# Two-layer transformer forward pass with two attention kinds and feed-forward blocks

A Trainium2 kernel in raw Bass, and a series of changes to it. Each change is traced through the code, then its result is given.

The kernel keeps the residual `res` in SBUF and streams weights through four `raw` slots loaded by the sync engine. The scalar engine copies each slab to `w_hi`, the vector engine writes the remainder to `w_lo`, and `pe` multiplies the high parts of transposed activations with both, and the low parts with `w_hi`, into the `acc` banks. Activations reach `xT`, `xqT` and `hid` by transposes through `tr[0]` and `tr[1]`, whose high part the scalar engine writes and whose low part the vector engine writes. Crossings between engines are ordered by counting semaphores, among them `raw_loaded`, `hi_ready`, `lo_ready` and `slab_done` for weights, `turned`, `turned_hi` and `turned_lo` for transposes, and `acc_free` for the accumulators. The pool engine builds constants and turns the sums of squares into `rstd`.

## The inputs

The reference program's inputs, by name, type and shape:

~~~text
x: float32 [1, 256, 2048]
attn_norm: float32 [2, 2048]
ffn_norm: float32 [2, 2048]
a_w_in: float32 [1, 2048, 6160]
a_b_f: float32 [1, 16]
a_w_out: float32 [1, 2048, 2048]
kv_norm: float32 [2048]
w_kv: float32 [2048, 4096]
b_w_q: float32 [1, 2048, 2048]
b_w_out: float32 [1, 2048, 2048]
ffn_w_gate: float32 [2, 2048, 5632]
ffn_w_up: float32 [2, 2048, 5632]
ffn_w_down: float32 [2, 5632, 2048]
final_norm: float32 [2048]
~~~

## The kernel

This version passes the check below. Parts that the changes do not touch are left out, as marked.

~~~python
from contextlib import ExitStack
import concourse.bass as bass
from concourse import mybir
F32 = mybir.dt.float32
F32R = mybir.dt.float32r
BF16 = mybir.dt.bfloat16
ALU = mybir.AluOpType
ACT = mybir.ActivationFunctionType
AX_X = mybir.AxisListType.X
P = 128
COLS = 512
KT = 4
RAW = 4
SPLIT = 2
AHEAD = 2
HEADS_G = 4
MASKED = -1e30
EPS = 1e-6
def build(nc, x, attn_norm, ffn_norm, a_w_in, a_b_f, a_w_out, kv_norm, w_kv, b_w_q, b_w_out,
          ffn_w_gate, ffn_w_up, ffn_w_down, final_norm, out):
    _, S, D = x.shape
    NH = a_b_f.shape[1]
    DH = D // NH
    FF = ffn_w_gate.shape[2]
    T = S // P
    KD = D // P
    KF = FF // P
    SCALE = float(DH) ** -0.5
    assert (S, DH, COLS) == (2 * P, P, HEADS_G * DH) and D == 4 * COLS and attn_norm.shape[0] == 2
    NG = NH // HEADS_G
    KG = KD // KT
    NF = FF // COLS
    ND = D // COLS
    DOWN = [KT] * 2 + [3] * 4 + [KT] * 6
    assert sum(DOWN) == KF and len(DOWN) % RAW == 0 and KG % RAW == 0
    QKV_STEPS = 3 * KG
    STEPS = NG * QKV_STEPS + ND * KG + NF * 2 * KG + ND * len(DOWN)
    BLOCKS = 3 * NG + ND + 2 * NF + ND
# ... lines 39 to 41 left out
    OUT_ORDER = [(0, 0), (0, 1), (0, 2), (1, 0), (1, 1), (1, 2), (0, 3), (1, 3)] + \
                [(b, k) for b in range(2, ND) for k in range(KG)]
    TJ_OUT = [ND, 2 * ND + NF + ND + KG]
    TJ_FFN = [TJ_OUT[0] + ND, TJ_OUT[1] + ND]
    TJ_DOWN = TJ_FFN[0] + NF
    TJ_Q = TJ_DOWN + ND
    assert TJ_Q + KG == TJ_OUT[1]
    FIRST_STAGE = 2 * KG + 1
    def stages(step):
        todo = []
        for stage in (3, 2, 1, 0):
            for back in (0, 1):
                j = step + back * QKV_STEPS - FIRST_STAGE - stage
                if 0 <= j < HEADS_G:
                    todo.append((stage, j, back))
        return todo
    with ExitStack() as ctx:
        def sb(name, shape, dt, where=None):
            return (where or ctx).enter_context(nc.sbuf_tensor(name, shape, dt))
        def sem(name):
            return ctx.enter_context(nc.semaphore(name))
        res = sb("res", [P, T, D], F32)
        with ExitStack() as last:
            final_gain = sb("final_gain", [P, D], F32, last)
        xT = sb("xT", [P, KD, 2, S], F32R)
        raw = sb("raw", [P, RAW, KT, COLS], F32)
        w_hi = sb("w_hi", [P, SPLIT, KT, COLS], F32R)
        w_lo = sb("w_lo", [P, SPLIT, KT, COLS], F32R)
        mix = sb("mix", [P, T, COLS], F32)
        ident = sb("ident", [P, P], F32)
        ident_b = sb("ident_b", [P, P], BF16)
        mask_q = sb("mask_q", [P, P], BF16)
# ... lines 74 to 76 left out
        neg_ones = sb("neg_ones", [P, P], F32)
        gains = sb("gains", [P, 5, KD], F32)
        sums = sb("sums", [P, 5, T, ND], F32)
        ssq = sb("ssq", [P, 5, T], F32)
# ... lines 81 to 85 left out
        row_sum = sb("row_sum", [P, T], F32)
        row_inv = sb("row_inv", [P, T], F32)
        with ExitStack() as region:
            oT = sb("oT", [P, NH, 2, S], F32R, region)
            kn = sb("kn", [P, T, COLS], F32, region)
            vn = sb("vn", [P, T, COLS], F32, region)
            qkT = sb("qkT", [P, 2, S], F32, region)
            work0 = sb("work0", [P, 3 * P], F32, region)
            work1 = sb("work1", [P, 3 * P], F32, region)
            probsT = sb("probsT", [P, 3 * P], F32, region)
            with ExitStack() as fox:
                neg_c = sb("neg_c", [P, NH, S], F32, fox)
                attn_rows = sb("attn_rows", [2 * KD, P], F32, fox)
                gain_rows = sb("gain_rows", [3 * KD, P], F32, fox)
                f_raw = sb("f_raw", [P, KD, NH], F32, fox)
                f_w = sb("f_w", [P, KD, 2, NH], F32R, fox)
                f_bias = sb("f_bias", [P, NH], F32, fox)
                f_part = sb("f_part", [P, T, NH], F32, fox)
                f_logit = sb("f_logit", [P, T, NH], F32, fox)
                f_abs = sb("f_abs", [P, T, NH], F32, fox)
                f_exp = sb("f_exp", [P, T, NH], F32, fox)
                f_log1p = sb("f_log1p", [P, T, NH], F32, fox)
                log_f = sb("log_f", [P, T, NH], F32, fox)
                c_tok = sb("c_tok", [P, T, NH], F32, fox)
                c_row = sb("c_row", [NH, S], F32, fox)
            with ExitStack() as stick:
                xqT = sb("xqT", [P, KD, 2, S], F32R, stick)
        hid = sb("hid", [P, KF, 2, S], F32R)
        c_dram = nc.dram_tensor("c_rows", [NH, S], F32, kind="Internal").ap()
        acc = [[ctx.enter_context(nc.psum_tensor(f"acc{a}{t}", [P, COLS], F32)) for t in range(T)]
               for a in range(2)]
        tr = [ctx.enter_context(nc.psum_tensor(f"tr{a}", [P, COLS], F32)) for a in range(2)]
        ps_s = ctx.enter_context(nc.psum_tensor("ps_s", [P, COLS], F32))
        ps_o = ctx.enter_context(nc.psum_tensor("ps_o", [P, COLS], F32))
        ps_z = [ps_s, tr[1]]
        x_loaded = [sem(f"x_loaded{b}") for b in range(ND)]
        attn_loaded = sem("attn_loaded")
        gains_loaded = sem("gains_loaded")
        f_loaded = sem("f_loaded")
        bias_loaded = sem("bias_loaded")
        ident_cleared = sem("ident_cleared")
        ident_ready = sem("ident_ready")
        consts_cleared = sem("consts_cleared")
        consts_ready = sem("consts_ready")
        gain_loaded = sem("gain_loaded")
        gained = sem("gained")
        gains_turned = sem("gains_turned")
        gains_ready = sem("gains_ready")
        raw_loaded = [sem(f"raw_loaded{i}") for i in range(RAW)]
        hi_ready = sem("hi_ready")
# ... lines 136 to 173 left out
        def tiles(w):
            return w.rearrange("(k p) n -> p k n", p=P)
        x_t = x[0].rearrange("(t p) d -> p t d", p=P)
        out_t = out[0].rearrange("(t p) d -> p t d", p=P)
        win_t = tiles(a_w_in[0])
        wkv_t = tiles(w_kv)
        wq_t = tiles(b_w_q[0])
# ... lines 181 to 184 left out
        QKV_KINDS = ["qkv", "kqv"]
        def qkv_source(layer, kind):
            if layer == 0:
                return win_t, "qkv".index(kind) * D
            return (wq_t, 0) if kind == "q" else (wkv_t, "kv".index(kind) * D)
        ATTN, FFN, KV = (0, 1), (2, 3), 4
        def cols(i):
            return slice(i * COLS, (i + 1) * COLS)
        def of(i, n=COLS):
            return bass.ds(i * n, n)
        block = ctx.enter_context(nc.Block())
        @block.sync
        def _(sp):
            def load(s, slot, src, kts):
                if not (isinstance(s, int) and s < RAW):
                    sp.wait_ge(lo_ready, s - RAW + 1)
                sp.dma_start(raw[:, slot % RAW, 0:kts, :], src).then_inc(raw_loaded[slot % RAW], 16)
            def load_x(b):
                sp.dma_start(res[:, :, cols(b)], x_t[:, :, cols(b)]).then_inc(x_loaded[b], 16)
            load_x(0)
            load_x(1)
            def qkv_group(layer, g):
                for step in range(QKV_STEPS):
                    if isinstance(g, int) and layer == 0 and step in (1, 2):
                        load_x(step + 1)
                    src, at = qkv_source(layer, QKV_KINDS[layer][step // KG])
                    k0 = step % KG * KT
                    load(layer * STEPS + g * QKV_STEPS + step, step,
                         src[:, k0:k0 + KT, bass.ds(g * COLS + at, COLS)], KT)
            def ffn_block(layer, j):
                for step in range(2 * KG):
                    src = (gate_t, up_t)[step // KG][layer]
                    k0 = step % KG * KT
                    load(layer * STEPS + at_ffn + j * 2 * KG + step, step,
                         src[:, k0:k0 + KT, of(j)], KT)
            def down_block(layer, b):
                k0 = 0
                for step, kts in enumerate(DOWN):
                    load(layer * STEPS + at_down + b * len(DOWN) + step, step,
                         down_t[layer][:, k0:k0 + kts, of(b)], kts)
                    k0 += kts
            for layer in range(2):
# ... lines 227 to 234 left out
                if layer == 1:
                    sp.wait_ge(slab_done, STEPS + at_down)
                    sp.dma_start(final_gain[:, :], final_norm.partition_broadcast(P)).then_inc(gain_loaded, 16)
                with sp.Fori(1, ND) as b:
                    down_block(layer, b)
# ... lines 240 to 244 left out
        def _(pool):
            pool.memset(ident[:], 0.0).then_inc(ident_cleared, 1)
            pool.wait_ge(ident_cleared, 1)
            pool.affine_select(out=ident[:], in_=ident[:], compare_op=ALU.not_equal, fill=1.0, base=0,
                               pattern=[[-1, P]], channel_multiplier=1).then_inc(ident_ready, 1)
            pool.memset(ident_b[:], 0.0).then_inc(consts_cleared, 1)
# ... lines 251 to 257 left out
            def select(t, compare, fill, base, row, col):
                pool.affine_select(out=t[:], in_=t[:], compare_op=compare, fill=fill, base=base,
                                   pattern=[[col, P]], channel_multiplier=row).then_inc(consts_ready, 1)
# ... lines 261 to 265 left out
            def norm(n):
                for b in range(1, ND):
                    pool.wait_ge(squares_ready, (n * ND + b + 1) * T)
                    if b > 1:
                        pool.wait_ge(pool_step, ND * n + b - 1)
                    left = sums[:, n, :, 0] if b == 1 else ssq[:, n, :]
                    pool.tensor_tensor(ssq[:, n, :], left, sums[:, n, :, b], ALU.add).then_inc(pool_step, 1)
                pool.wait_ge(pool_step, ND * n + ND - 1)
                pool.tensor_scalar(meansq[:, n, :], ssq[:, n, :], 1.0 / D, EPS, ALU.mult, ALU.add)\
                    .then_inc(pool_step, 1)
                pool.wait_ge(pool_step, ND * n + ND)
                pool.tensor_tensor(rstd[:, n, :], meansq[:, n, :], neg_half[:], ALU.pow).then_inc(rstd_ready, 1)
# ... lines 278 to 281 left out
            pool.dma_start(neg_c[:, :, :].rearrange("p h s -> p (h s)"),
                           c_dram.rearrange("h s -> (h s)").partition_broadcast(P)).then_inc(neg_c_loaded, 16)
            for n in range(1, 5):
                norm(n)
        @block.scalar
        def _(act):
            def split_hi(s, slot, kts=KT):
                act.wait_ge(raw_loaded[slot % RAW], raw_uses(s, slot))
                if not (isinstance(s, int) and s < SPLIT):
                    act.wait_ge(slab_done, s - SPLIT + 1)
                act.activation(w_hi[:, slot % SPLIT, 0:kts, :], raw[:, slot % RAW, 0:kts, :], ACT.Copy)\
                    .then_inc(hi_ready, 1)
            def raw_uses(s, slot):
                return 16 // RAW * (s - slot % RAW) + 16
            def turn_hi(n, dst, k0, gain=None):
                for a in range(2):
                    act.wait_ge(turned, 2 * n + a + 1)
                    if gain is None:
                        last = act.activation(dst[:, bass.ds(k0 + 2 * a, 2), 0, :],
                                              tr[a][:, :].rearrange("p (k s) -> p k s", k=2), ACT.Copy)
                    else:
                        for i in range(2):
                            last = act.activation(dst[:, k0 + 2 * a + i, 0, :], tr[a][:, of(i, S)],
                                                  ACT.Copy, scale=gains[:, gain, bass.ds(k0 + 2 * a + i, 1)])
                    last.then_inc(turned_hi, 1)
            def squares(n, b):
                for t in range(T):
                    act.activation((ps_o, ps_s)[t][:, :], res[:, t, of(b)], ACT.Square,
                                   accum_out=sums[:, n, t, bass.ds(b, 1)]).then_inc(squares_ready, 1)
            def stage(layer, number, j, g):
                n = layer * NH + g * HEADS_G + j
                if number == 0:
                    act.wait_ge(qk_turned, n + 1)
                    act.activation(qkT[:, :, :].rearrange("p a s -> p (a s)"), tr[0][:, :], ACT.Copy)\
                        .then_inc(qk_copied, 1)
                elif number == 1 and layer == 0:
# ... lines 318 to 329 left out
                elif number == 2:
                    act.wait_ge(probs_turned, n + 1)
                    if layer == 0:
                        act.activation(probsT[:, :], tr[1][:, 0:3 * P], ACT.Copy).then_inc(probsT_ready, 1)
                    else:
                        act.activation(probsT[:, :], ps_z[j % 2][:, 0:3 * P], ACT.Exp).then_inc(probsT_ready, 1)
                elif number == 3:
                    act.wait_ge(head_summed, n + 1)
                    act.activation(oT[:, g * HEADS_G + j, 0, :], ps_o[:, 0:S], ACT.Copy).then_inc(head_hi, 1)
            def await_down(layer, b):
                act.wait_ge(acc_free, 2 * (layer * BLOCKS + BLOCKS - ND + b + 1))
                act.wait_ge(squares_ready, ((2 + 2 * layer) * ND + b) * T)
            def down_residual(layer, b):
                squares(2 + 2 * layer, b)
                if layer == 0:
                    for t in range(T):
                        copy = act.activation(mix[:, t, :], res[:, t, of(b)], ACT.Copy)
                    copy.then_inc(res_copied, 1)
            act.dma_start(attn_rows[:, :], attn_norm.rearrange("a (k p) -> (a k) p", p=P)).then_inc(attn_loaded, 16)
            act.preload_act_table_set("natural_log_exp_and_others")
            act.dma_start(gain_rows[0:2 * KD, :], ffn_norm.rearrange("a (k p) -> (a k) p", p=P)).then_inc(gains_loaded, 16)
            act.dma_start(gain_rows[2 * KD:3 * KD, :], kv_norm.rearrange("(k p) -> k p", p=P)).then_inc(gains_loaded, 16)
            act.dma_start(f_raw[:, :, :], win_t[:, :, 3 * D:3 * D + NH]).then_inc(f_loaded, 16)
            act.dma_start(f_bias[:, :], a_b_f[0].partition_broadcast(P)).then_inc(bias_loaded, 16)
            act.wait_ge(gains_turned, 1)
            act.activation(gains[:, 0:2, :].rearrange("p a k -> p (a k)"), tr[0][:, 0:2 * KD], ACT.Copy)\
                .then_inc(gains_ready, 1)
            act.wait_ge(gains_ready, 1)
            turn_hi(0, xT, 0, ATTN[0])
            split_hi(0, 0)
            turn_hi(1, xT, KT, ATTN[0])
            split_hi(1, 1)
            act.wait_ge(f_loaded, 16)
            act.activation(f_w[:, :, 0, :], f_raw[:, :, :], ACT.Copy).then_inc(f_split_hi, 1)
            act.wait_ge(gains_turned, 2)
            act.activation(gains[:, 2:5, :].rearrange("p a k -> p (a k)"), ps_o[:, 0:3 * KD], ACT.Copy)\
                .then_inc(gains_ready, 1)
            def qkv_group(layer, g, first):
                for step in range(QKV_STEPS):
                    s = layer * STEPS + g * QKV_STEPS + step
                    if first and layer == 1 and step == 0:
                        await_down(0, ND - 1)
                    split_hi(s + AHEAD, step + AHEAD)
                    if first and layer == 1 and step == 0:
                        down_residual(0, ND - 1)
                    if first and layer == 0 and step < 2:
                        turn_hi(2 + step, xT, (2 + step) * KT, ATTN[0])
                    if first and layer == 0 and 1 <= step <= 2:
                        for b in (2 * step - 2, 2 * step - 1):
                            for t in range(T):
                                if b + t > 0:
                                    act.wait_ge(squares_ready, b * T + t)
                                act.activation(ps_o[:, :], res[:, t, cols(b)], ACT.Square,
                                               accum_out=sums[:, 0, t, b:b + 1]).then_inc(squares_ready, 1)
                    if first and layer == 1 and step == 1:
                        turn_hi(TJ_DOWN + ND - 1, xT, (ND - 1) * KT, KV)
                    if first and layer == 1 and 2 <= step < 2 + KG:
                        turn_hi(TJ_Q + step - 2, xqT, (step - 2) * KT, ATTN[1])
                    if first and layer == 0 and step == KG:
                        act.wait_ge(f_step, 2)
                        act.activation(f_abs[:, :, :], f_logit[:, :, :], ACT.Abs).then_inc(f_act, 1)
                        act.wait_ge(f_act, 1)
                        act.activation(f_exp[:, :, :], f_abs[:, :, :], ACT.Exp, scale=-1.0).then_inc(f_act, 1)
                        act.wait_ge(f_act, 2)
                        act.activation(f_log1p[:, :, :], f_exp[:, :, :], ACT.Ln, bias=1.0).then_inc(f_act, 1)
                    for number, j, back in stages(step):
                        if not (first and back):
                            stage(layer, number, j, g - back)
            for layer in range(2):
# ... lines 399 to 403 left out
                for i, (b, k) in enumerate(OUT_ORDER):
# ... lines 405 to 409 left out
                    if k == KG - 1:
                        act.wait_ge(acc_free, 2 * (layer * BLOCKS + 3 * NG + b + 1))
                        act.wait_ge(squares_ready, ((1 + 2 * layer) * ND + b) * T)
                        squares(1 + 2 * layer, b)
                    turn = OUT_TURNS.get(i)
                    if turn is not None:
                        turn_hi(TJ_OUT[layer] + turn, xT, turn * KT, FFN[layer])
                def ffn_block(j, first):
                    for step in range(2 * KG):
# ... lines 419 to 431 left out
                        if step == 1:
                            if first:
                                turn_hi(TJ_OUT[layer] + ND - 1, xT, (ND - 1) * KT, FFN[layer])
                            else:
                                turn_hi(TJ_FFN[layer] + j - 1, hid, (j - 1) * KT)
                ffn_block(0, True)
                with act.Fori(1, NF) as j:
# ... lines 439 to 463 left out
        def _(dve):
            def split_lo(s, slot, kts=KT):
                dve.wait_ge(hi_ready, s + 1)
                dve.tensor_tensor(w_lo[:, slot % SPLIT, 0:kts, :], raw[:, slot % RAW, 0:kts, :],
                                  w_hi[:, slot % SPLIT, 0:kts, :].bitcast(F32), ALU.subtract)\
                    .then_inc(lo_ready, 1)
            def turn_lo(n, dst, k0, gain=None):
                for a in range(2):
                    dve.wait_ge(turned_hi, 2 * n + a + 1)
                    if gain is None:
                        last = dve.tensor_tensor(dst[:, bass.ds(k0 + 2 * a, 2), 1, :],
                                                 tr[a][:, :].rearrange("p (k s) -> p k s", k=2),
                                                 dst[:, bass.ds(k0 + 2 * a, 2), 0, :].bitcast(F32), ALU.subtract)
                    else:
                        for i in range(2):
                            k = k0 + 2 * a + i
                            last = dve.scalar_tensor_tensor(
                                out=dst[:, k, 1, :], in0=tr[a][:, of(i, S)], scalar=gains[:, gain, bass.ds(k, 1)],
                                in1=dst[:, k, 0, :].bitcast(F32), op0=ALU.mult, op1=ALU.subtract)
                    last.then_inc(turned_lo, 1)
            def tile_summed(t, blk, s):
                if t == 0:
                    dve.wait_ge(acc0_ready, blk + 1)
                else:
                    dve.wait_ge(slab_done, s + 1)
            def take_qkv(layer, kind, blk, s, bank):
                for t in range(T):
                    tile_summed(t, blk, s)
                    dst = {"q": mix, "k": kn, "v": vn}[kind]
                    dve.tensor_scalar(dst[:, t, :], bank[t][:, :], rstd[:, 2 * layer, t:t + 1],
                                      SCALE if kind == "q" else None, ALU.mult,
                                      *([ALU.mult] if kind == "q" else [])).then_inc(acc_free, 1)
            def take_residual(b, blk, s, bank):
                for t in range(T):
                    tile_summed(t, blk, s)
                    dve.tensor_tensor(res[:, t, of(b)], res[:, t, of(b)], bank[t][:, :], ALU.add)\
                        .then_inc(acc_free, 1)
            def apply_gain(b):
                dve.wait_ge(squares_ready, (4 * ND + b + 1) * T)
                dve.wait_ge(gain_loaded, 16)
                for t in range(T):
                    dve.tensor_tensor(res[:, t, of(b)], res[:, t, of(b)], final_gain[:, of(b)], ALU.mult)\
                        .then_inc(gained, 1)
            def early(layer, number, j, g):
                n = layer * NH + g * HEADS_G + j
                h = g * HEADS_G + j
                if number == 1 and layer == 0:
                    dve.wait_ge(scored, n + 1)
                    for t, (a, b) in enumerate(((0, P), (P, 3 * P))):
                        last = dve.scalar_tensor_tensor(
                            out=work0[:, a:b], in0=ps_s[:, a:b], scalar=c_tok[:, t, bass.ds(h, 1)],
                            in1=neg_c[:, h, 0:b - a], op0=ALU.add, op1=ALU.add)
                    last.then_inc(shifted, 1)
                    dve.wait_ge(shifted, n + 1)
                    for t, (a, b) in enumerate(((0, P), (P, 3 * P))):
                        last = dve.tensor_reduce(row_max[:, t:t + 1], work0[:, a:b], AX_X, ALU.max)
                    last.then_inc(max_found, 1)
                    dve.wait_ge(max_found, n + 1)
                    dve.tensor_scalar(neg_max[:, :], row_max[:, :], -1.0, None, ALU.mult)\
                        .then_inc(max_negated, 1)
            def late(layer, number, j, g):
# ... lines 525 to 531 left out
                    last.then_inc(probs_ready, 1)
                elif number == 1:
                    dve.wait_ge(log_ready, n - NH + 1)
                    dve.scalar_tensor_tensor(out=work1[:, :], in0=ps_z[j % 2][:, 0:3 * P], scalar=0.0,
                                             in1=work0[:, :], op0=ALU.max, op1=ALU.add).then_inc(probs_ready, 1)
                elif number == 3:
                    dve.wait_ge(head_hi, n + 1)
                    dve.tensor_tensor(oT[:, g * HEADS_G + j, 1, :], ps_o[:, 0:S],
                                      oT[:, g * HEADS_G + j, 0, :].bitcast(F32), ALU.subtract)\
                        .then_inc(head_ready, 1)
            dve.wait_ge(gains_ready, 1)
            turn_lo(0, xT, 0, ATTN[0])
            split_lo(0, 0)
            turn_lo(1, xT, KT, ATTN[0])
            split_lo(1, 1)
            dve.wait_ge(f_split_hi, 1)
            dve.tensor_tensor(f_w[:, :, 1, :], f_raw[:, :, :], f_w[:, :, 0, :].bitcast(F32), ALU.subtract)\
                .then_inc(f_split_lo, 1)
            def qkv_group(layer, g, first):
                for step in range(QKV_STEPS):
                    s = layer * STEPS + g * QKV_STEPS + step
                    which = step // KG
                    if step % KG == KG - 1:
                        if first and step == KG - 1:
                            dve.wait_ge(rstd_ready, 1 + 2 * layer)
                        take_qkv(layer, QKV_KINDS[layer][which], layer * BLOCKS + 3 * g + which, s,
                                 acc[(which + layer) % 2])
                    if first and layer == 0 and step == KG:
                        dve.wait_ge(f_summed, 1)
                        dve.wait_ge(bias_loaded, 16)
                        for part, dst, add in ((0, f_part, None), (1, f_logit, f_part)):
                            if part == 1:
                                dve.wait_ge(f_step, 1)
                            for t in range(T):
                                at = (2 * t + part) * NH
                                mine = dve.scalar_tensor_tensor(
                                    out=dst[:, t, :], in0=ps_s[:, at:at + NH], scalar=rstd[:, 0, t:t + 1],
                                    in1=f_bias[:, :] if add is None else add[:, t, :],
                                    op0=ALU.mult, op1=ALU.add)
                            mine.then_inc(f_step, 1)
                    if first and layer == 0 and step == KG + 2:
                        dve.wait_ge(c_summed, 1)
                        dve.tensor_scalar(c_tok[:, :, :].rearrange("p t h -> p (t h)"), ps_s[:, 0:T * NH],
                                          -1.0, None, ALU.mult).then_inc(c_copied, 1)
                        dve.tensor_copy(c_row[:, :], ps_o[0:NH, 0:S]).then_inc(c_copied, 1)
                    if first and layer == 0 and step == FIRST_STAGE + 1:
                        dve.wait_ge(neg_c_loaded, 16)
                        dve.wait_ge(c_copied, 2)
                    todo = [(number, j, back) for number, j, back in stages(step) if not (first and back)]
                    for number, j, back in todo:
                        early(layer, number, j, g - back)
                    split_lo(s + AHEAD, step + AHEAD)
                    if first and layer == 0 and step < 2:
                        turn_lo(2 + step, xT, (2 + step) * KT, ATTN[0])
                    if first and layer == 1 and step == 1:
                        turn_lo(TJ_DOWN + ND - 1, xT, (ND - 1) * KT, KV)
                    if first and layer == 1 and 2 <= step < 2 + KG:
                        turn_lo(TJ_Q + step - 2, xqT, (step - 2) * KT, ATTN[1])
                    if first and layer == 0 and step == KG:
                        dve.wait_ge(f_act, 3)
                        dve.scalar_tensor_tensor(out=log_f[:, :, :], in0=f_logit[:, :, :], scalar=0.0,
                                                 in1=f_log1p[:, :, :], op0=ALU.min, op1=ALU.subtract)\
                            .then_inc(f_step, 1)
                    for number, j, back in todo:
                        late(layer, number, j, g - back)
            for layer in range(2):
# ... lines 598 to 600 left out
                for i, (b, k) in enumerate(OUT_ORDER):
# ... lines 602 to 608 left out
                    for number, j in todo:
                        late(layer, number, j, NG - 1)
                    turn = OUT_TURNS.get(i)
                    if turn is not None:
                        turn_lo(TJ_OUT[layer] + turn, xT, turn * KT, FFN[layer])
                def ffn_block(j, first):
                    for step in range(2 * KG):
# ... lines 616 to 635 left out
                        if step == 1:
                            if first:
                                turn_lo(TJ_OUT[layer] + ND - 1, xT, (ND - 1) * KT, FFN[layer])
                            else:
                                turn_lo(TJ_FFN[layer] + j - 1, hid, (j - 1) * KT)
                ffn_block(0, True)
                with dve.Fori(1, NF) as j:
                    ffn_block(j, False)
                def down_block(b, first=False, last=False):
                    for step in range(len(DOWN)):
# ... lines 646 to 651 left out
                        if step == 1 and first:
                            turn_lo(TJ_FFN[layer] + NF - 1, hid, (NF - 1) * KT)
                        elif step == 1 and layer == 0:
                            turn_lo(TJ_DOWN + b - 1, xT, (b - 1) * KT, KV)
# ... lines 656 to 673 left out
        def _(pe):
            def slab(s, slot, kts, stat, k0, bank, first, last, blk, back=2, gates=None):
                pe.wait_ge(lo_ready, s + 1)
                for t in range(T):
                    if first and not (isinstance(blk, int) and blk < back):
                        pe.wait_ge(acc_free, 2 * (blk - back) + t + 1)
                    for k in range(kts):
                        for part, w in ((0, w_hi), (0, w_lo), (1, w_hi)):
                            mm = pe.matmul(bank[t][:, :], stat[:, k0 + k, part, t * P:(t + 1) * P],
                                           w[:, slot % SPLIT, k, :],
                                           start=(first and k == 0 and part == 0 and w is w_hi),
                                           stop=(last and k == kts - 1 and part == 1))
                            if gates is not None and w is w_hi:
                                kt, at = gates * KT + k, 2 * t * NH
                                gate = pe.matmul(ps_s[:, at:at + (2 - part) * NH],
                                                 xT[:, kt, part, t * P:(t + 1) * P],
                                                 f_w[:, kt, 0:2 - part, :].rearrange("p a h -> p (a h)"),
                                                 start=(kt == 0 and t == 0 and part == 0),
                                                 stop=(kt == KD - 1 and t == T - 1 and part == 1),
                                                 skip_group_check=True)
                    if t == 0 and last:
                        mm.then_inc(acc0_ready, 1)
                mm.then_inc(slab_done, 1)
                if gates == KG - 1:
                    gate.then_inc(f_summed, 1)
            def turn(n, src, b):
                for a in range(2):
                    if n_past_first(n):
                        pe.wait_ge(turned_lo, 2 * n + a - 1)
                    for i in range(2):
                        for t in range(T):
                            mm = pe.transpose(tr[a][:, i * S + t * P:i * S + (t + 1) * P],
                                              src(t, b, 2 * a + i), ident[:, :])
                    mm.then_inc(turned, 1)
            def n_past_first(n):
                return not (isinstance(n, int) and n == 0)
            def from_res(t, b, i):
                return res[:, t, b * COLS + i * P:b * COLS + (i + 1) * P]
            def from_mix(t, b, i):
                return mix[:, t, i * P:(i + 1) * P]
            def stage(layer, number, j, g):
                n = layer * NH + g * HEADS_G + j
                head = slice(j * DH, (j + 1) * DH)
                if number == 0:
                    if j == 0:
                        pe.wait_ge(acc_free, 2 * (layer * BLOCKS + 3 * g + 2))
                    for a, src in enumerate((mix, kn)):
                        for t in range(T):
                            mm = pe.transpose(tr[0][:, a * S + t * P:a * S + (t + 1) * P],
                                              src[:, t, head], ident[:, :])
                    mm.then_inc(qk_turned, 1)
                elif number == 1 and layer == 0:
# ... lines 726 to 743 left out
                elif number == 2 and layer == 0:
                    pe.wait_ge(probs_ready, n + 1)
                    for i in range(3):
                        mm = pe.transpose(tr[1][:, i * P:(i + 1) * P], work1[:, i * P:(i + 1) * P], ident[:, :])
                    mm.then_inc(probs_turned, 1)
                elif number == 2:
# ... lines 750 to 756 left out
                                   skip_group_check=True)
                    mm.then_inc(probs_turned, 1)
                else:
                    if j == 0:
                        pe.wait_ge(acc_free, 2 * (layer * BLOCKS + 3 * g + 3))
                    if not (isinstance(n, int) and n == 0):
                        pe.wait_ge(head_ready, n)
                    pe.wait_ge(probsT_ready, n + 1)
                    pe.matmul(ps_o[:, 0:S], vn[:, 0, head], probsT[:, 0:S], start=True, stop=False)
                    mm = pe.matmul(ps_o[:, P:S], vn[:, 1, head], probsT[:, S:S + P], start=False, stop=True)
                    mm.then_inc(head_summed, 1)
            pe.wait_ge(ident_ready, 1)
            pe.wait_ge(attn_loaded, 16)
            pe.transpose(tr[0][:, 0:2 * KD], attn_rows[:, :], ident[0:2 * KD, 0:2 * KD]).then_inc(gains_turned, 1)
            pe.wait_ge(gains_ready, 1)
            for b in range(2):
                pe.wait_ge(x_loaded[b], 16)
                turn(b, from_res, b)
            pe.wait_ge(gains_loaded, 16 * 2)
            pe.transpose(ps_o[:, 0:3 * KD], gain_rows[:, :], ident[0:3 * KD, 0:3 * KD]).then_inc(gains_turned, 1)
            def qkv_group(layer, g, first):
                for step in range(QKV_STEPS):
                    s = layer * STEPS + g * QKV_STEPS + step
                    which, k = divmod(step, KG)
                    kind = QKV_KINDS[layer][which]
                    stat = xqT if layer == 1 and kind == "q" else xT
                    if first and which == 0:
                        pe.wait_ge(turned_lo, 2 * ((TJ_DOWN if layer else 0) + k + 1))
                    if first and stat is xqT:
                        pe.wait_ge(turned_lo, 2 * (TJ_Q + k + 1))
                    slab(s, step, KT, stat, k * KT, acc[(which + layer) % 2], k == 0, k == KG - 1,
                         layer * BLOCKS + 3 * g + which, 1 if which == 0 and not first else 2,
                         step - 1 if first and layer == 0 and 1 <= step <= KG else None)
                    if first and layer == 0 and step < 2:
                        pe.wait_ge(x_loaded[2 + step], 16)
                        turn(2 + step, from_res, 2 + step)
                    if first and layer == 0 and step == 0:
                        pe.wait_ge(f_split_lo, 1)
                    if first and layer == 1 and step == 1:
                        pe.wait_ge(acc_free, 2 * BLOCKS)
                        turn(TJ_DOWN + ND - 1, from_res, ND - 1)
                    if first and layer == 1 and 2 <= step < 2 + KG:
                        turn(TJ_Q + step - 2, from_res, step - 2)
                    if first and layer == 0 and step == KG + 2:
                        pe.wait_ge(consts_ready, 5)
                        pe.wait_ge(f_step, 3)
                        pe.matmul(ps_s[:, 0:NH], neg_prefix[:, :], log_f[:, 0, :], start=True, stop=True)
                        pe.matmul(ps_s[:, NH:2 * NH], neg_ones[:, :], log_f[:, 0, :], start=True, stop=False)
                        pe.matmul(ps_s[:, NH:2 * NH], neg_prefix[:, :], log_f[:, 1, :], start=False, stop=True)
                        pe.matmul(ps_o[0:NH, 0:P], log_f[:, 0, :], neg_prefix[:, :], start=True, stop=True)
                        pe.matmul(ps_o[0:NH, P:S], log_f[:, 0, :], neg_ones[:, :], start=True, stop=False)
                        mm = pe.matmul(ps_o[0:NH, P:S], log_f[:, 1, :], neg_prefix[:, :], start=False, stop=True)
                        mm.then_inc(c_summed, 1)
                    if first and layer == 0 and step == FIRST_STAGE:
                        pe.wait_ge(c_copied, 2)
                    for number, j, back in stages(step):
                        if not (first and back):
                            stage(layer, number, j, g - back)
            for layer in range(2):
# ... lines 816 to 818 left out
                for i, (b, k) in enumerate(OUT_ORDER):
# ... lines 820 to 826 left out
                    if t is not None:
                        pe.wait_ge(acc_free, 2 * (layer * BLOCKS + 3 * NG + t + 1))
                        turn(TJ_OUT[layer] + t, from_res, t)
                def ffn_block(j, first):
                    for step in range(2 * KG):
                        which, k = divmod(step, KG)
                        blk = layer * BLOCKS + 3 * NG + ND + 2 * j
                        if first and which == 0:
                            pe.wait_ge(turned_lo, 2 * (TJ_OUT[layer] + k + 1))
                        slab(layer * STEPS + at_ffn + j * 2 * KG + step, step, KT, xT, k * KT,
                             acc[(1 + which + layer) % 2], k == 0, k == KG - 1, blk + which)
                        if step == 1:
                            pe.wait_ge(acc_free, 2 * blk)
                            if first:
                                turn(TJ_OUT[layer] + ND - 1, from_res, ND - 1)
                            else:
                                turn(TJ_FFN[layer] + j - 1, from_mix, 0)
                ffn_block(0, True)
                with pe.Fori(1, NF) as j:
                    ffn_block(j, False)
                def down_block(b, first=False):
                    k0 = 0
                    blk = layer * BLOCKS + BLOCKS - ND + b
                    for step, kts in enumerate(DOWN):
# ... lines 851 to 856 left out
                        if step == 1 and first:
                            pe.wait_ge(acc_free, 2 * blk)
                            turn(TJ_FFN[layer] + NF - 1, from_mix, 0)
                        elif step == 1 and layer == 0:
                            pe.wait_ge(res_copied, b)
# ... lines 862 to 865 left out
OUT_TURNS = {8: 0, 9: 1, 13: 2}
_INS = ["x", "attn_norm", "ffn_norm", "a_w_in", "a_b_f", "a_w_out", "kv_norm", "w_kv", "b_w_q", "b_w_out",
        "ffn_w_gate", "ffn_w_up", "ffn_w_down", "final_norm"]
def kernel(**inputs):
# ... lines 870 to 875 left out
    for name in _INS:
        a = _np.ascontiguousarray(inputs[name])
        arrays[f"in_{name}_dram"] = a
        args.append(nc.dram_tensor(f"in_{name}_dram", a.shape, _mybir.dt.from_np(a.dtype), kind="ExternalInput").ap())
    shape = inputs["x"].shape
    args.append(nc.dram_tensor("out_0_dram", shape, _mybir.dt.float32, kind="ExternalOutput").ap())
# ... lines 882 to 885 left out
~~~

## The check

Each version is built for the chip and then run in the instruction-level simulator with its race detector on. The run must end, and the outputs must be finite and agree with the reference within bounds. A version can fail by a data race (a PSUM bank conflict among them), a semaphore race, a deadlock, NaN or inf, wrong values, a read of memory that it has not written, or a refusal by the build. The simulator fills memory that was never written with NaN and refuses most reads of bytes that still belong to an earlier tile.

## Change 1, to the kernel above

~~~diff
--- before.py
+++ after.py
@@ -95,8 +95,7 @@
             probsT = sb("probsT", [P, 3 * P], F32, region)
             with ExitStack() as fox:
                 neg_c = sb("neg_c", [P, NH, S], F32, fox)
-                attn_rows = sb("attn_rows", [2 * KD, P], F32, fox)
-                gain_rows = sb("gain_rows", [3 * KD, P], F32, fox)
+                gain_rows = sb("gain_rows", [5 * KD, P], F32, fox)
                 f_raw = sb("f_raw", [P, KD, NH], F32, fox)
                 f_w = sb("f_w", [P, KD, 2, NH], F32R, fox)
                 f_bias = sb("f_bias", [P, NH], F32, fox)
@@ -119,7 +118,6 @@
         ps_o = ctx.enter_context(nc.psum_tensor("ps_o", [P, COLS], F32))
         ps_z = [ps_s, tr[1]]
         x_loaded = [sem(f"x_loaded{b}") for b in range(ND)]
-        attn_loaded = sem("attn_loaded")
         gains_loaded = sem("gains_loaded")
         f_loaded = sem("f_loaded")
         bias_loaded = sem("bias_loaded")
@@ -345,25 +343,24 @@
                     for t in range(T):
                         copy = act.activation(mix[:, t, :], res[:, t, of(b)], ACT.Copy)
                     copy.then_inc(res_copied, 1)
-            act.dma_start(attn_rows[:, :], attn_norm.rearrange("a (k p) -> (a k) p", p=P)).then_inc(attn_loaded, 16)
+            for at, g in ((ATTN[0], attn_norm), (FFN[0], ffn_norm), (KV, kv_norm.rearrange("(a d) -> a d", a=1))):
+                act.dma_start(gain_rows[at * KD:(at + g.shape[0]) * KD, :], g.rearrange("a (k p) -> (a k) p", p=P))\
+                    .then_inc(gains_loaded, 16)
             act.preload_act_table_set("natural_log_exp_and_others")
-            act.dma_start(gain_rows[0:2 * KD, :], ffn_norm.rearrange("a (k p) -> (a k) p", p=P)).then_inc(gains_loaded, 16)
-            act.dma_start(gain_rows[2 * KD:3 * KD, :], kv_norm.rearrange("(k p) -> k p", p=P)).then_inc(gains_loaded, 16)
-            act.dma_start(f_raw[:, :, :], win_t[:, :, 3 * D:3 * D + NH]).then_inc(f_loaded, 16)
-            act.dma_start(f_bias[:, :], a_b_f[0].partition_broadcast(P)).then_inc(bias_loaded, 16)
             act.wait_ge(gains_turned, 1)
-            act.activation(gains[:, 0:2, :].rearrange("p a k -> p (a k)"), tr[0][:, 0:2 * KD], ACT.Copy)\
+            act.activation(gains[:, :, :].rearrange("p a k -> p (a k)"), tr[0][:, 0:5 * KD], ACT.Copy)\
                 .then_inc(gains_ready, 1)
             act.wait_ge(gains_ready, 1)
             turn_hi(0, xT, 0, ATTN[0])
+            act.dma_start(f_raw[:, :, :], win_t[:, :, 3 * D:3 * D + NH]).then_inc(f_loaded, 16)
+            act.dma_start(f_bias[:, :], a_b_f[0].partition_broadcast(P)).then_inc(bias_loaded, 16)
+            turn_hi(1, xT, KT, ATTN[0])
+            turn_hi(2, xT, 2 * KT, ATTN[0])
             split_hi(0, 0)
-            turn_hi(1, xT, KT, ATTN[0])
+            turn_hi(3, xT, 3 * KT, ATTN[0])
             split_hi(1, 1)
             act.wait_ge(f_loaded, 16)
             act.activation(f_w[:, :, 0, :], f_raw[:, :, :], ACT.Copy).then_inc(f_split_hi, 1)
-            act.wait_ge(gains_turned, 2)
-            act.activation(gains[:, 2:5, :].rearrange("p a k -> p (a k)"), ps_o[:, 0:3 * KD], ACT.Copy)\
-                .then_inc(gains_ready, 1)
             def qkv_group(layer, g, first):
                 for step in range(QKV_STEPS):
                     s = layer * STEPS + g * QKV_STEPS + step
@@ -373,9 +370,7 @@
                     if first and layer == 1 and step == 0:
                         down_residual(0, ND - 1)
                     if first and layer == 0 and step < 2:
-                        turn_hi(2 + step, xT, (2 + step) * KT, ATTN[0])
-                    if first and layer == 0 and 1 <= step <= 2:
-                        for b in (2 * step - 2, 2 * step - 1):
+                        for b in (2 * step, 2 * step + 1):
                             for t in range(T):
                                 if b + t > 0:
                                     act.wait_ge(squares_ready, b * T + t)
@@ -541,8 +536,10 @@
                         .then_inc(head_ready, 1)
             dve.wait_ge(gains_ready, 1)
             turn_lo(0, xT, 0, ATTN[0])
+            turn_lo(1, xT, KT, ATTN[0])
+            turn_lo(2, xT, 2 * KT, ATTN[0])
             split_lo(0, 0)
-            turn_lo(1, xT, KT, ATTN[0])
+            turn_lo(3, xT, 3 * KT, ATTN[0])
             split_lo(1, 1)
             dve.wait_ge(f_split_hi, 1)
             dve.tensor_tensor(f_w[:, :, 1, :], f_raw[:, :, :], f_w[:, :, 0, :].bitcast(F32), ALU.subtract)\
@@ -581,8 +578,6 @@
                     for number, j, back in todo:
                         early(layer, number, j, g - back)
                     split_lo(s + AHEAD, step + AHEAD)
-                    if first and layer == 0 and step < 2:
-                        turn_lo(2 + step, xT, (2 + step) * KT, ATTN[0])
                     if first and layer == 1 and step == 1:
                         turn_lo(TJ_DOWN + ND - 1, xT, (ND - 1) * KT, KV)
                     if first and layer == 1 and 2 <= step < 2 + KG:
@@ -766,14 +761,12 @@
                     mm = pe.matmul(ps_o[:, P:S], vn[:, 1, head], probsT[:, S:S + P], start=False, stop=True)
                     mm.then_inc(head_summed, 1)
             pe.wait_ge(ident_ready, 1)
-            pe.wait_ge(attn_loaded, 16)
-            pe.transpose(tr[0][:, 0:2 * KD], attn_rows[:, :], ident[0:2 * KD, 0:2 * KD]).then_inc(gains_turned, 1)
+            pe.wait_ge(gains_loaded, 16 * 3)
+            pe.transpose(tr[0][:, 0:5 * KD], gain_rows[:, :], ident[0:5 * KD, 0:5 * KD]).then_inc(gains_turned, 1)
             pe.wait_ge(gains_ready, 1)
-            for b in range(2):
+            for b in range(ND):
                 pe.wait_ge(x_loaded[b], 16)
                 turn(b, from_res, b)
-            pe.wait_ge(gains_loaded, 16 * 2)
-            pe.transpose(ps_o[:, 0:3 * KD], gain_rows[:, :], ident[0:3 * KD, 0:3 * KD]).then_inc(gains_turned, 1)
             def qkv_group(layer, g, first):
                 for step in range(QKV_STEPS):
                     s = layer * STEPS + g * QKV_STEPS + step
@@ -787,9 +780,6 @@
                     slab(s, step, KT, stat, k * KT, acc[(which + layer) % 2], k == 0, k == KG - 1,
                          layer * BLOCKS + 3 * g + which, 1 if which == 0 and not first else 2,
                          step - 1 if first and layer == 0 and 1 <= step <= KG else None)
-                    if first and layer == 0 and step < 2:
-                        pe.wait_ge(x_loaded[2 + step], 16)
-                        turn(2 + step, from_res, 2 + step)
                     if first and layer == 0 and step == 0:
                         pe.wait_ge(f_split_lo, 1)
                     if first and layer == 1 and step == 1:
~~~

The change loads all five gain vectors into `gain_rows`, transposes them once through `tr[0]`, and moves all four `xT` turns of the first norm ahead of the first slab, with `squares_ready` work one step earlier. Two things are to be checked: whether `turn`, `turn_hi` and `turn_lo` can all advance in their new order alongside the splits, and whether every block of `res` has landed before its squares read it.

In `turn(n)`, the wait `2 * n + a - 1` on `turned_lo` makes turns 1, 2 and 3 await counts 1 and 2, 3 and 4, 5 and 6. `turn_hi` and `turn_lo` both run in the order 0, 1, 2, split 0, 3, split 1. `split_hi(0, 0)` awaits only `raw_loaded[0]` at 16, and `split_lo(0, 0)` awaits `hi_ready` at 1, which follows `turn_hi(2, ...)`. `turn_lo(2, ...)` has brought `turned_lo` to 6 before that split, so `turn(3, ...)` depends on no slab, and the fourth turn brings 8, the highest count the first group's slabs await.

The sync engine issues `load_x(2)` and `load_x(3)` before `raw` loads 1 and 2, ahead of its first `lo_ready` wait at load 4. `pe` awaits `x_loaded[b]` at 16 before each turn, and `turn_hi(3, ...)` awaits `turned` at 8 before any squares run, so all four blocks have landed.

The 80 gain columns pass through `tr[0]` after `gains_loaded` reaches 48, the full count of three loads. `gains_ready` orders their copy before turn 0 overwrites that bank.

Verdict: it passes the check.

Result: the version passed the check.

## Change 2, to the kernel above

~~~diff
--- before.py
+++ after.py
@@ -541,8 +541,10 @@
                         .then_inc(head_ready, 1)
             dve.wait_ge(gains_ready, 1)
             turn_lo(0, xT, 0, ATTN[0])
+            turn_lo(1, xT, KT, ATTN[0])
+            turn_lo(2, xT, 2 * KT, ATTN[0])
             split_lo(0, 0)
-            turn_lo(1, xT, KT, ATTN[0])
+            turn_lo(3, xT, 3 * KT, ATTN[0])
             split_lo(1, 1)
             dve.wait_ge(f_split_hi, 1)
             dve.tensor_tensor(f_w[:, :, 1, :], f_raw[:, :, :], f_w[:, :, 0, :].bitcast(F32), ALU.subtract)\
~~~

The change adds `turn_lo` calls for turns 2 and 3 to the vector engine's opening sequence and moves the one for turn 1 ahead of `split_lo(0, 0)`. Two things are to be checked: whether the `turned_hi` counts that these calls await can be reached before `split_lo(0, 0)` has run, and whether `turned_lo` rises exactly once for each half of each turn.

On the scalar engine, `turn_hi(0, ...)` and `turn_hi(1, ...)` raise `turned_hi` to 4. The moved `turn_lo(1, xT, KT, ATTN[0])` awaits 3 and 4 and is served. `turn_lo(2, ...)` awaits 5, which only `turn_hi(2 + step, ...)` at step 0 of `qkv_group` gives. Ahead of that call stands `split_hi(s + AHEAD, step + AHEAD)` for slab 2, which awaits `slab_done` at 1. Slab 0 on `pe` awaits `lo_ready` at 1, and `pe` calls `turn(2 + step, ...)` only behind that slab. `split_lo(0, 0)`, the first to raise `lo_ready`, now stands behind `turn_lo(2, ...)`.

The circle closes: the vector engine holds for `turned_hi` at 5 with 4 given, the scalar engine for `slab_done` at 1 with 0, and `pe` for `lo_ready` at 1 with 0.

For `turned_lo` there is a second fault. `qkv_group` still calls `turn_lo(2 + step, ...)` at steps 0 and 1, so six calls give 12 increments for four turns' eight halves. Those calls lie behind the blocked wait, so the deadlock is met first.

Verdict: it deadlocks.

Result: the version deadlocked.

~~~text
DeadlockException: Deadlock detected!
simulate(): machine quiescent with 58 timeline(s) still parked — deadlock:
  core 0 I-2344: parked on SemWait { wait: SyncWait { sync_type: semaphore, id: 127, ant_name: Some("turned_hi"), wait_mode: sem_ge_imm, wait_value: Some(5), wait_reg: None }, receive_overhead_ns: 7 }
  core 0 I-2345: parked on DeviceAcquire { device: Engine { engine: DVE, component: WAIT_STAGE }, role: OTHER, parts: DeviceParts { mask: 65535, mode: 0 } }
  core 0 I-2347: parked on DeviceAcquire { device: Engine { engine: DVE, component: WAIT_STAGE }, role: OTHER, parts: DeviceParts { mask: 65535, mode: 0 } }
  core 0 I-2348: parked on DeviceAcquire { device: Engine { engine: DVE, component: WAIT_STAGE }, role: OTHER, parts: DeviceParts { mask: 65535, mode: 0 } }
[cut]
~~~

## Change 3, to the kernel above

~~~diff
--- before.py
+++ after.py
@@ -199,14 +199,10 @@
                 if not (isinstance(s, int) and s < RAW):
                     sp.wait_ge(lo_ready, s - RAW + 1)
                 sp.dma_start(raw[:, slot % RAW, 0:kts, :], src).then_inc(raw_loaded[slot % RAW], 16)
-            def load_x(b):
+            for b in range(ND):
                 sp.dma_start(res[:, :, cols(b)], x_t[:, :, cols(b)]).then_inc(x_loaded[b], 16)
-            load_x(0)
-            load_x(1)
             def qkv_group(layer, g):
                 for step in range(QKV_STEPS):
-                    if isinstance(g, int) and layer == 0 and step in (1, 2):
-                        load_x(step + 1)
                     src, at = qkv_source(layer, QKV_KINDS[layer][step // KG])
                     k0 = step % KG * KT
                     load(layer * STEPS + g * QKV_STEPS + step, step,
~~~

The change replaces `load_x` with a loop that issues all four loads of `res` before any weight load on the sync engine. Two things are to be checked: whether the loads into `raw` still meet the `lo_ready` waits and `raw_loaded` counts of their slots, and whether every `x_loaded[b]` gets its single increment before `pe` turns that block.

`load` awaits `lo_ready` at `s - RAW + 1` only from s = 4 on, so loads 0 to 3 fill the four `raw` slots with no wait and load 4 awaits 1. That count comes from `split_lo(0, 0)`, which follows `split_hi(0, 0)` through `hi_ready`, so both readers have finished with slot 0 before it is refilled. The four loads of `res` now stand ahead of load 0, wait for nothing and add to `x_loaded`, never to `raw_loaded`. Each slot therefore counts 16 for its first load and 32 for its second, as `raw_uses` asks.

The loop gives each of `x_loaded[0]` to `x_loaded[3]` one load and one increment of 16. `pe` awaits the first two in `for b in range(2)` and the others at `pe.wait_ge(x_loaded[2 + step], 16)`, each before the turn of that block. The scalar engine squares blocks 0 and 1 at step 1 and blocks 2 and 3 at step 2. By then `turn_hi(2 + step, ...)` at step 1 has awaited `turned` at 8, which follows all four waits on `pe`, so every block read has landed.

Verdict: it passes the check.

Result: the version passed the check.
